# A change to a kernel

A Trainium2 kernel in Tile for eight cores. Each change is traced through the code before it is run; then its result is given, and at the end why.

## The inputs

From the reference program:

~~~python
D_MODEL = 1024
BATCH = 1
SEQ = 1024
DEPTH = 1
POOL_WINDOWS = (2, 4, 8, 16)
POOL_GROUP = D_MODEL // 8
POOL_WIDTH = POOL_GROUP * len(POOL_WINDOWS)
N_HEADS = 8
HEAD_DIM = 64
ATTN_WIDTH = N_HEADS * HEAD_DIM
KV_LATENT = 128
IDX_HEADS = 8
IDX_DIM = 64
TOPK_MAX = 256
Q_BLOCK = 128
D_FF = 4 * D_MODEL
NUM_BUCKETS = 32
MAX_DISTANCE = 128
MAX_EXACT = NUM_BUCKETS // 2
ALPHA = (2 * DEPTH) ** 0.25
BETA = (8 * DEPTH) ** -0.25
LN_EPS = 1e-5
MIX_WIDTH = POOL_WIDTH + ATTN_WIDTH
SPLIT_SIZES = (POOL_WIDTH, ATTN_WIDTH, KV_LATENT, IDX_HEADS * IDX_DIM, IDX_DIM, IDX_HEADS)
D_IN = sum(SPLIT_SIZES)
SPLIT_POINTS = tuple(int(v) for v in np.cumsum(SPLIT_SIZES)[:-1])
kernel_name = "hymba_pool_dsa_deepnorm_trunk"
_drawn_inputs = setup_float32
def setup_float32(seed: int = 0) -> dict:
    key = jax.random.key(0)
    ks = jax.random.split(key, 20)
    def nrm(k, shape, scale):
        return jax.random.normal(k, shape, jnp.float32) * scale
    L = DEPTH
    return {
        "x": nrm(ks[0], (BATCH, SEQ, D_MODEL), 1.0),
        "emb_ln_g": 1.0 + nrm(ks[1], (D_MODEL,), 0.02),
        "emb_ln_b": nrm(ks[2], (D_MODEL,), 0.02),
        "rel_bias": nrm(ks[3], (NUM_BUCKETS, N_HEADS), 0.5),
        "w_in": nrm(ks[4], (L, D_MODEL, D_IN), D_MODEL ** -0.5),
        "pool_w": nrm(ks[5], (L, len(POOL_WINDOWS), POOL_GROUP, POOL_GROUP), POOL_GROUP ** -0.5),
        "pool_scale": 1.0 + nrm(ks[6], (L, POOL_WIDTH), 0.02),
        "kv_norm_g": 1.0 + nrm(ks[7], (L, KV_LATENT), 0.02),
        "w_uk": nrm(ks[8], (L, KV_LATENT, N_HEADS, HEAD_DIM), KV_LATENT ** -0.5),
        "w_uv": nrm(ks[9], (L, KV_LATENT, N_HEADS, HEAD_DIM), KV_LATENT ** -0.5 * BETA),
        "w_o": nrm(ks[10], (L, MIX_WIDTH, D_MODEL), MIX_WIDTH ** -0.5 * BETA),
        "ln1_g": 1.0 + nrm(ks[11], (L, D_MODEL), 0.02),
        "ln1_b": nrm(ks[12], (L, D_MODEL), 0.02),
        "w_up": nrm(ks[13], (L, D_MODEL, D_FF), D_MODEL ** -0.5),
        "w_down": nrm(ks[14], (L, D_FF, D_MODEL), D_FF ** -0.5 * BETA),
        "ln2_g": 1.0 + nrm(ks[15], (L, D_MODEL), 0.02),
        "ln2_b": nrm(ks[16], (L, D_MODEL), 0.02),
    }
def setup_float32(seed=0):
    import zlib
    import numpy as np
    out = dict(_drawn_inputs(seed))
    spreads = {}
    factors = {'emb_ln_b': 2.691,
     'rel_bias': 6.246,
     'pool_scale': 8.0,
     'kv_norm_g': 8.0,
     'ln1_g': 2.713,
     'ln1_b': 2.799,
     'ln2_g': 2.853,
     'ln2_b': 2.857}
    for name, (base, spread) in spreads.items():
        noise = np.random.default_rng([zlib.crc32(name.encode()), seed]).standard_normal(out[name].shape)
        drawn = base * np.exp(spread * noise) if base else spread * noise
        out[name] = __import__('jax').numpy.asarray(drawn.astype(out[name].dtype))
    for name, factor in factors.items():
        out[name] = (out[name] * factor).astype(out[name].dtype)
    return out
def setup_inputs():
    return {k: jnp.asarray(v).astype(jnp.bfloat16) for k, v in setup_float32(0).items()}
~~~

## The kernel

This version passes the check below.

~~~python
import math
from statistics import NormalDist
import numpy as np
import concourse.bass as bass
from concourse import mybir
BF = mybir.dt.bfloat16
F16 = mybir.dt.float16
F32 = mybir.dt.float32
F32R = mybir.dt.float32r
AF = mybir.ActivationFunctionType
OP = mybir.AluOpType
NEG = -1.0e30
ALPHA = 2.0 ** 0.25
EPS = 1e-5
NIT = 7
BIG = 3.0e38
MC = 8
ID0 = MC + 8 + NIT + 3
def input_shard_spec():
    return {}
def _const_f32():
    t = np.zeros((8, 128, ID0 + 128), np.float32)
    for r in range(8):
        for q in range(128):
            pos = 64 * r + q if q < 64 else 64 * (15 - r) + (q - 64)
            n = pos + 1
            t[r, q, 0] = pos
            if n > 256:
                z = NormalDist().inv_cdf(1.0 - min(256.0 / n, 1.0 - 0.2 / n))
                t[r, q, 1] = z
                t[r, q, 4] = 1.0 / (n * max(NormalDist().pdf(z), 0.15))
            t[r, q, 2] = 0.0 if n > 256 else -2.0e29
            t[r, q, 3] = 0.0 if r == 0 else 1.0
    t[:, :, MC : MC + 8] = np.arange(8)
    t[:, :, MC + 8 : MC + 8 + NIT] = 2.0 * 0.5 ** np.arange(NIT)
    t[:, :, MC + 8 + NIT] = -0.5
    t[:, :, MC + 8 + NIT + 1] = 0.5
    t[:, :, ID0:] = np.eye(128)
    return t
def _pool_corr():
    c = np.ones((8, 1, 4, 16), np.float32)
    for g, w in enumerate((2, 4, 8, 16)):
        for t in range(16):
            c[0, 0, g, t] = w / min(t + 1, w)
    return c.reshape(8, 1, 64)
def _bucket_onehot():
    oh = np.zeros((32, 1536), np.float32)
    for j in range(1536):
        n = max(1023 - j, 0)
        if n < 16:
            b = n
        else:
            v = np.log(np.float32(n) / np.float32(16)) / np.float32(math.log(8.0)) * np.float32(16)
            b = min(16 + int(v), 31)
        oh[b, j] = 1.0
    return oh
def _bf16(a):
    import ml_dtypes
    return np.asarray(a, np.float32).astype(ml_dtypes.bfloat16)
def kernel(tc, ins, outs):
    nc = tc.nc
    out = outs[0]
    V, S, G, T = nc.vector, nc.scalar, nc.gpsimd, nc.tensor
    cf_d = nc.inline_tensor(_const_f32(), name="constf")
    corr_d = nc.inline_tensor(_pool_corr(), name="pcorr")
    oh_d = nc.inline_tensor(_bf16(_bucket_onehot()), name="bucketonehot")
    cb = np.zeros((128, 256), np.float32)
    cb[:, 0:128] = np.eye(128)
    for q in range(64):
        cb[q, 128 + 63 - q] = cb[64 + q, 128 + 127 - q] = 1.0
    cb_d = nc.inline_tensor(_bf16(cb), name="constb")
    tab_d = nc.dram_tensor("bias_tab", [8, 1536], BF)
    pid = nc.partition_id()
    grp = [list(range(8))]
    def gate(dma, trig):
        tc.add_manual_dep(
            dma.ins,
            trig.ins.name,
            mybir.DependencyInfo(mybir.DependencyClass.Sync, mybir.DependencyReason.DATA),
            reason="bulk load issued after the send",
        )
    with tc.sbuf_pool(name="cst", bufs=1) as cp, tc.sbuf_pool(name="ring", bufs=12) as rp, tc.psum_pool(
        name="ps", bufs=1
    ) as pp, tc.manual_schedule():
        def mm_bank(shape, dt=F32):
            return pp.tile(shape, dt, name="mmb", tag="mm", bufs=4)
        def sc_bank(shape, dt=F32):
            return pp.tile(shape, dt, name="scb", tag="sc", bufs=2)
        def acc_bank():
            return pp.tile([128, 512], F32, name="accb", tag="acc", bufs=2)
        def ring(shape, dt, name):
            return rp.tile(shape, dt, name=name, tag="ring", bufs=12)
        def small(name, n=1):
            return cp.tile([128, n], F32, name=name)
        x = cp.tile([128, 1024], BF, name="x", tag="xob")
        nc.sync.dma_start(out=x[0:64, :], in_=ins["x"][0, bass.ds(pid * 64, 64), :])
        nc.sync.dma_start(out=x[64:128, :], in_=ins["x"][0, bass.ds(960 - pid * 64, 64), :])
        cf = cp.tile([128, ID0 + 128], F32, name="cf")
        cbt = cp.tile([128, 256], BF, name="cbt")
        nc.scalar.dma_start(out=cf[:], in_=cf_d[bass.ds(pid, 1), :, :].rearrange("a p c -> p (a c)"))
        gcb = cp.tile([128, 2, 8], BF, name="gcb")
        nc.scalar.dma_start(out=gcb[:, 0, :], in_=ins["emb_ln_g"][:].rearrange("(k p) -> p k", p=128), allow_slow_non_contiguous=True)
        nc.scalar.dma_start(out=gcb[:, 1, :], in_=ins["emb_ln_b"][:].rearrange("(k p) -> p k", p=128), allow_slow_non_contiguous=True)
        wi = ins["w_in"][0].rearrange("(k p) n -> p k n", p=128)
        w_ik = cp.tile([128, 8, 136], BF, name="w_ik")
        w_c = cp.tile([128, 8, 128], BF, name="w_c")
        w_iq = ring([128, 8, 512], BF, "w_iq")
        nc.sync.dma_start(out=w_ik[:, :, 64:136], in_=wi[:, :, 1664:1736])
        nc.sync.dma_start(out=w_c[:], in_=wi[:, :, 1024:1152])
        nc.sync.dma_start(out=w_iq[:], in_=wi[:, :, 1152:1664])
        relb = cp.tile([32, 8], BF, name="relb")
        nc.sync.dma_start(out=relb[:], in_=ins["rel_bias"][:, :])
        ohtab = ring([128, 2, 1536], BF, "ohtab")
        oh, tab_s = ohtab[0:32, 0, :], ohtab[0:8, 1, :]
        nc.sync.dma_start(out=oh, in_=oh_d[:, :])
        kvg = cp.tile([128, 1], BF, name="kvg")
        nc.sync.dma_start(out=kvg[:], in_=ins["kv_norm_g"][0].rearrange("(p o) -> p o", o=1))
        nc.sync.dma_start(out=cbt[:], in_=cb_d[:, :])
        idf = cf[:, ID0 : ID0 + 128]
        mhalf = cf[:, MC + 8 + NIT : MC + 8 + NIT + 1]
        half = cf[:, MC + 8 + NIT + 1 : MC + 8 + NIT + 2]
        idb = cbt[:, 0:128]
        flip = cbt[:, 128:256]
        wz = cp.tile([128, 512], BF, name="wz")
        V.memset(wz[:], 0.0)
        dmy = sc_bank([128, 512])
        for i in range(11):
            T.matmul(dmy[:], wz[:, 0:128], wz[:], start=True, stop=True)
        kpi = cp.tile([128, 1024], F16, name="kpi", tag="p2", bufs=4)
        G.iota(kpi[:, 0:512], [[1, 512]], base=0, channel_multiplier=0, allow_small_or_imprecise_dtypes=True)
        G.iota(kpi[:, 512:1024], [[-64, 8], [1, 64]], base=960, channel_multiplier=0, allow_small_or_imprecise_dtypes=True)
        gcol = cp.tile([128, 2, 8], F32, name="gcol")
        G.tensor_copy(gcol[:], gcb[:])
        def rstd(mv, tagn, eps):
            ve = small("ve" + tagn)
            V.tensor_scalar(out=ve[:], in0=mv[:, 1:2], scalar1=eps, scalar2=None, op0=OP.add)
            rs = small("rs" + tagn)
            G.tensor_tensor(out=rs[:], in0=ve[:], in1=mhalf, op=OP.pow)
            return rs
        st0 = cp.tile([128, 2, 6], F32, name="st0")
        for j in range(2):
            V.bn_stats(st0[:, j, :], x[:, j * 512 : (j + 1) * 512])
        mv0 = small("mv0", 2)
        V.bn_aggr(mv0[:], st0[:].rearrange("p a b -> p (a b)"))
        rs0 = rstd(mv0, "0", EPS)
        G.tensor_copy(w_ik[:, :, 0:64], w_ik[:, :, 64:128])
        xn = cp.tile([128, 1024], F32, name="xn", tag="big4k", bufs=3)
        xt = cp.tile([128, 8, 128], F32, name="xt", tag="big4k", bufs=3)
        xTh = cp.tile([128, 8, 128], BF, name="xTh")
        xTl = cp.tile([128, 8, 128], BF, name="xTl")
        for j in range(2):
            V.tensor_scalar(
                out=xn[:, j * 512 : j * 512 + 512],
                in0=x[:, j * 512 : j * 512 + 512],
                scalar1=mv0[:, 0:1],
                scalar2=rs0[:],
                op0=OP.subtract,
                op1=OP.mult,
            )
        for j in range(2):
            pt = mm_bank([128, 4, 128])
            for k in range(4):
                T.transpose(pt[:, k, :], xn[:, (4 * j + k) * 128 : (4 * j + k + 1) * 128], idf)
            for k in range(4):
                kk = 4 * j + k
                if k == 3:
                    S.activation(xt[:, kk, :], pt[:, k, :], AF.Identity, bias=gcol[:, 1, kk : kk + 1], scale=gcol[:, 0, kk : kk + 1])
                else:
                    V.tensor_scalar(
                        out=xt[:, kk, :], in0=pt[:, k, :], scalar1=gcol[:, 0, kk : kk + 1], scalar2=gcol[:, 1, kk : kk + 1], op0=OP.mult, op1=OP.add
                    )
            S.copy(xTh[:, 4 * j : 4 * j + 4, :], xt[:, 4 * j : 4 * j + 4, :])
            (G if j == 0 else V).tensor_tensor(
                out=xTl[:, 4 * j : 4 * j + 4, :], in0=xt[:, 4 * j : 4 * j + 4, :], in1=xTh[:, 4 * j : 4 * j + 4, :], op=OP.subtract
            )
        agA = cp.tile([128, 128], F32R, name="agA")
        agC = cp.tile([128, 128], BF, name="agC")
        agU = cp.tile([128, 128], BF, name="agU")
        ad = ring([128, 2, 8, 128], F32R, "allA_diag")
        allA, diag = ad[:, 0, :, :], ad[:, 1, :, :]
        allC = cp.tile([128, 8, 128], BF, name="allC")
        allU = cp.tile([128, 8, 128], BF, name="allU")
        pik = mm_bank([128, 128])
        pc = mm_bank([128, 128])
        for k in range(8):
            T.matmul(pik[:], w_ik[:, k, 0:128], xTh[:, k, :], start=(k == 0), stop=False)
        for k in range(8):
            T.matmul(pik[:], w_ik[:, k, 0:128], xTl[:, k, :], start=False, stop=(k == 7))
        for k in range(8):
            T.matmul(pc[:], xTh[:, k, :], w_c[:, k, :], start=(k == 0), stop=(k == 7))
        S.copy(agA[:], pik[:])
        with tc.collective(replica_groups=grp, shared_outs=[allA, allC[:]], sems=2) as cc:
            rA, rC = cc.sems
            incA = cc.remote_dma_broadcast_einops(allA, agA[:], remote_sem=rA, repeat="R p f -> S p R f")
            csq = cp.tile([128, 128], F32, name="csq")
            css = small("css")
            S.activation(csq[:], pc[:], AF.Square, accum_out=css[:])
            cve = small("cve")
            V.tensor_scalar(out=cve[:], in0=css[:], scalar1=1.0 / 128, scalar2=EPS, op0=OP.mult, op1=OP.add)
            crs = small("crs")
            G.tensor_tensor(out=crs[:], in0=cve[:], in1=mhalf, op=OP.pow)
            cn = cp.tile([128, 128], F32, name="cn")
            V.tensor_scalar(out=cn[:], in0=pc[:], scalar1=crs[:], scalar2=None, op0=OP.mult)
            piw = mm_bank([128, 8])
            for k in range(8):
                T.matmul(piw[:], xTh[:, k, :], w_ik[:, k, 128:136], start=(k == 0), stop=False)
            for k in range(8):
                T.matmul(piw[:], xTl[:, k, :], w_ik[:, k, 128:136], start=False, stop=(k == 7))
            aiw = small("aiw", 8)
            siw = small("siw", 8)
            S.activation(aiw[:], piw[:], AF.Abs)
            S.activation(siw[:], piw[:], AF.Sign)
            iqT = cp.tile([128, 4, 128], F32R, name="iqT")
            for g2 in range(2):
                pq = mm_bank([128, 2, 128])
                for gg in range(2):
                    g = 2 * g2 + gg
                    for k in range(8):
                        lw = w_iq[:, k, g * 128 : (g + 1) * 128]
                        T.matmul(pq[:, gg, :], lw, xTh[:, k, :], start=(k == 0), stop=False)
                        T.matmul(pq[:, gg, :], lw, xTl[:, k, :], start=False, stop=(k == 7))
                    if g == 0:
                        pct = mm_bank([128, 128])
                        T.transpose(pct[:], cn[:], idf)
                        V.tensor_scalar(out=agC[:], in0=pct[:], scalar1=kvg[:], scalar2=None, op0=OP.mult)
                if g2 == 0:
                    S.copy(iqT[:, 2 * g2 : 2 * g2 + 2, :], pq[:])
                else:
                    V.tensor_copy(iqT[:, 2 * g2 : 2 * g2 + 2, :], pq[:])
            incC = cc.remote_dma_broadcast_einops(allC[:], agC[:], remote_sem=rC, repeat="R p f -> S p R f")
            trigC = cc.last_trigger
            cc.wait_inc(rA, incA, acquire=[allA])
            cc.wait_inc(rC, incC, acquire=[allC[:]])
        for h in range(8):
            G.tensor_scalar(out=diag[:, h, :], in0=idf, scalar1=siw[:, h : h + 1], scalar2=0.0, op0=OP.mult, op1=OP.add)
        cmask = cp.tile([128, 1024], BF, name="cmask")
        G.tensor_scalar(out=cmask[:], in0=kpi[:], scalar1=cf[:, 0:1], scalar2=NEG, op0=OP.is_gt, op1=OP.mult)
        for j in range(3):
            pb = mm_bank([128, 512])
            T.matmul(pb[0:8, :], relb[:], oh[:, j * 512 : (j + 1) * 512], start=True, stop=True)
            if j == 1:
                V.tensor_copy(tab_s[:, j * 512 : (j + 1) * 512], pb[0:8, :])
            else:
                S.copy(tab_s[:, j * 512 : (j + 1) * 512], pb[0:8, :])
        w_q = ring([128, 8, 512], BF, "w_q")
        gate(nc.sync.dma_start(out=w_q[:], in_=wi[:, :, 512:1024]), trigC)
        w_uk = cp.tile([128, 512], BF, name="w_uk")
        nc.sync.dma_start(out=w_uk[:], in_=ins["w_uk"][0].rearrange("c h d -> c (h d)"))
        nc.sync.dma_start(out=tab_d[:, :], in_=tab_s)
        w_u = ring([128, 8, 512], BF, "w_u")
        nc.sync.dma_start(out=w_u[:], in_=wi[:, :, 0:512])
        tbase = tab_d[:, :]
        biasT = []
        for g in range(2):
            bt = ring([128, 4, 1024], BF, "bias%d" % g)
            nc.sync.dma_start(
                out=bt[0:64, :, 0:512],
                in_=bass.AP(tbase.tensor, 960 + g * 4 * 1536 - pid * 64, [[1, 64], [1536, 4], [1, 512]]),
            )
            nc.sync.dma_start(
                out=bt[64:128, :, :],
                in_=bass.AP(tbase.tensor, pid * 64 + g * 4 * 1536, [[1, 64], [1536, 4], [1, 1024]]),
            )
            biasT.append(bt)
        pwt = cp.tile([128, 4, 128], BF, name="pwt")
        nc.sync.dma_start(out=pwt[:], in_=ins["pool_w"][0].rearrange("g c d -> c g d"))
        psc = cp.tile([128, 4], BF, name="psc")
        nc.sync.dma_start(out=psc[:], in_=ins["pool_scale"][0].rearrange("(g p) -> p g", p=128), allow_slow_non_contiguous=True)
        corr = cp.tile([128, 64], F32, name="corr")
        nc.sync.dma_start(out=corr[:], in_=corr_d[bass.ds(pid, 1), 0, :].partition_broadcast(128))
        w_uv = cp.tile([128, 512], BF, name="w_uv")
        nc.sync.dma_start(out=w_uv[:], in_=ins["w_uv"][0].rearrange("c h d -> c (h d)"))
        g1b = cp.tile([128, 2, 8], BF, name="g1b")
        nc.sync.dma_start(out=g1b[:, 0, :], in_=ins["ln1_g"][0].rearrange("(k p) -> p k", p=128), allow_slow_non_contiguous=True)
        nc.sync.dma_start(out=g1b[:, 1, :], in_=ins["ln1_b"][0].rearrange("(k p) -> p k", p=128), allow_slow_non_contiguous=True)
        score = [sc_bank([128, 512]) for _ in range(2)]
        units = [(hf, h) for hf in range(2) for h in range(8)]
        LAG = 2
        rls = {}
        for i in range(len(units) + LAG):
            if i < len(units):
                hf, h = units[i]
                pb = (h % 2) * 64
                pd = mm_bank([128, 512])
                T.matmul(pd[:], iqT[pb : pb + 64, h // 2, :], allA[pb : pb + 64, :, hf * 64 : hf * 64 + 64], start=True, stop=True)
                rl = cp.tile([128, 512], F32R, name="rl", tag="p2", bufs=4)
                if i % 2 == 0:
                    S.activation(rl[:], pd[:], AF.Relu, scale=aiw[:, h : h + 1])
                else:
                    V.tensor_scalar(out=rl[:], in0=pd[:], scalar1=aiw[:, h : h + 1], scalar2=0.0, op0=OP.mult, op1=OP.max)
                rls[i] = rl
            if i >= LAG:
                hf, h = units[i - LAG]
                T.matmul(score[hf][:], diag[:, h, :], rls.pop(i - LAG)[:], start=(h == 0), stop=(h == 7))
        wukT = cp.tile([128, 4, 128], BF, name="wukT")
        pw = mm_bank([128, 4, 128], BF)
        for g in range(4):
            T.transpose(pw[:, g, :], w_uk[:, g * 128 : (g + 1) * 128], idb)
        S.copy(wukT[:], pw[:])
        qT = cp.tile([128, 4, 128], BF, name="qT")
        pq = mm_bank([128, 4, 128])
        for g in range(4):
            for k in range(8):
                T.matmul(pq[:, g, :], w_q[:, k, g * 128 : (g + 1) * 128], xTh[:, k, :], start=(k == 0), stop=(k == 7))
        S.copy(qT[:], pq[:])
        qlT = cp.tile([128, 8, 128], BF, name="qlT")
        pls = [mm_bank([128, 4, 128]) for _ in range(2)]
        for h in range(8):
            pb = (h % 2) * 64
            T.matmul(pls[h % 2][:, h // 2, :], wukT[pb : pb + 64, h // 2, :], qT[pb : pb + 64, h // 2, :], start=True, stop=True)
        for e in range(2):
            S.mul(qlT[:].rearrange("p (g e) n -> p e g n", e=2)[:, e, :, :], pls[e][:], 0.125)
        uext = cp.tile([128, 4, 2, 80], BF, name="uext")
        pu = mm_bank([128, 4, 128])
        for g in range(4):
            for k in range(8):
                T.matmul(pu[:, g, :], w_u[:, k, g * 128 : (g + 1) * 128], xTh[:, k, :], start=(k == 0), stop=(k == 7))
        for g in range(4):
            S.copy(uext[:, g, :, 16:80], pu[:, g, :].rearrange("p (b t) -> p b t", b=2))
        G.tensor_copy(agU[:].rearrange("p (b g t) -> p g b t", b=2, g=4), uext[:, :, :, 64:80])
        with tc.collective(replica_groups=grp, shared_outs=[allU[:]], sems=1) as cc:
            (rU,) = cc.sems
            incU = cc.remote_dma_broadcast_einops(allU[:], agU[:], remote_sem=rU, repeat="R p f -> S p R f")
            trigU = cc.last_trigger
            cc.wait_inc(rU, incU, acquire=[allU[:]])
        Ls = [ring([128, 2, 1024], F32, "L%d" % i) for i in range(4)]
        def logits(h):
            for hf in range(2):
                pl = mm_bank([128, 512])
                T.matmul(pl[:], qlT[:, h, :], allC[:, :, hf * 64 : hf * 64 + 64], start=True, stop=False)
                bt = biasT[h // 4]
                if hf:
                    T.matmul(
                        pl[:], flip[64:128, :], bt[64:128, h % 4, 512:1024].rearrange("p (s i) -> p s i", s=8)[:, ::-1, :], start=False, stop=True
                    )
                else:
                    T.matmul(pl[:], flip, bt[:, h % 4, 0:512], start=False, stop=True)
                S.copy(Ls[h // 2][:, h % 2, hf * 512 : hf * 512 + 512], pl[:])
        sst = cp.tile([128, 2, 6], F32, name="sst")
        for hf in range(2):
            V.bn_stats(sst[:, hf, :], score[hf][:])
        smv = small("smv", 2)
        V.bn_aggr(smv[:], sst[:].rearrange("p a b -> p (a b)"))
        ssd = small("ssd")
        G.tensor_tensor(out=ssd[:], in0=smv[:, 1:2], in1=half, op=OP.pow)
        ssb = cp.tile([128, 1024], F32, name="ssb", tag="big4k", bufs=3)
        for hf in range(2):
            V.tensor_tensor(out=ssb[:, hf * 512 : hf * 512 + 512], in0=score[hf][:], in1=cmask[:, hf * 512 : hf * 512 + 512], op=OP.add)
        th = cp.tile([128, 1], F32, name="th", bufs=2)
        V.scalar_tensor_tensor(out=th[:], in0=cf[:, 1:2], scalar=ssd[:], in1=smv[:, 0:1], op0=OP.mult, op1=OP.add)
        sl = small("sl")
        G.tensor_tensor(out=sl[:], in0=ssd[:], in1=cf[:, 4:5], op=OP.mult)
        junk = cp.tile([128, 1024], BF, name="junk", tag="h2", bufs=2)
        def count(th):
            cnt = cp.tile([128, 1], F32, name="cnt", bufs=2)
            V.tensor_scalar(out=junk[:], in0=ssb[:], scalar1=th[:], scalar2=0.0, op0=OP.is_ge, op1=OP.add, accum_out=cnt[:])
            return cnt
        cnt = count(th)
        dnw = small("dnw")
        V.tensor_scalar(out=dnw[:], in0=cnt[:], scalar1=251.5, scalar2=sl[:], op0=OP.subtract, op1=OP.mult)
        th2 = cp.tile([128, 1], F32, name="th", bufs=2)
        V.tensor_tensor(out=th2[:], in0=th[:], in1=dnw[:], op=OP.add)
        th = th2
        cnt = count(th)
        hst = small("hst")
        ndw = small("ndw")
        V.tensor_scalar(out=ndw[:], in0=dnw[:], scalar1=-0.5, scalar2=None, op0=OP.mult)
        V.scalar_tensor_tensor(out=hst[:], in0=dnw[:], scalar=0.5, in1=ndw[:], op0=OP.mult, op1=OP.max)
        hst2 = small("hst2")
        V.scalar_tensor_tensor(out=hst2[:], in0=ssd[:], scalar=0.02, in1=hst[:], op0=OP.mult, op1=OP.add)
        stp = small("stp", NIT)
        V.tensor_scalar(out=stp[:], in0=cf[:, MC + 8 : MC + 8 + NIT], scalar1=hst2[:], scalar2=None, op0=OP.mult)
        for i in range(NIT):
            dl = cp.tile([128, 1], F32, name="dl", bufs=2)
            V.tensor_scalar(out=dl[:], in0=cnt[:], scalar1=251.5, scalar2=0.5, op0=OP.is_ge, op1=OP.subtract)
            th2 = cp.tile([128, 1], F32, name="th", bufs=2)
            V.scalar_tensor_tensor(out=th2[:], in0=dl[:], scalar=stp[:, i : i + 1], in1=th[:], op0=OP.mult, op1=OP.add)
            th = th2
            cnt = count(th)
        below = cp.tile([128, 1024], F32, name="below", tag="big4k", bufs=3)
        V.scalar_tensor_tensor(out=below[:], in0=junk[:], scalar=NEG, in1=ssb[:], op0=OP.mult, op1=OP.add)
        m8 = small("m8", 8)
        V.max(m8[:], below[:])
        jj = small("jj")
        V.tensor_scalar(out=jj[:], in0=cnt[:], scalar1=-1.0, scalar2=255.0, op0=OP.mult, op1=OP.add)
        V.tensor_scalar(out=jj[:], in0=jj[:], scalar1=0.0, scalar2=7.0, op0=OP.max, op1=OP.min)
        pick = small("pick", 8)
        thr = small("thr")
        V.scalar_tensor_tensor(out=pick[:], in0=cf[:, MC : MC + 8], scalar=jj[:], in1=m8[:], op0=OP.is_equal, op1=OP.mult, accum_out=thr[:])
        V.tensor_scalar(out=thr[:], in0=thr[:], scalar1=cf[:, 2:3], scalar2=-2.0e29, op0=OP.add, op1=OP.max)
        nm = cp.tile([128, 1024], BF, name="nm", tag="h2", bufs=2)
        V.tensor_scalar(out=nm[:], in0=ssb[:], scalar1=thr[:], scalar2=NEG, op0=OP.is_lt, op1=OP.mult)
        for h in range(4):
            logits(h)
        cnat = cp.tile([128, 8, 128], BF, name="cnat")
        pt = mm_bank([128, 8, 128], BF)
        for k in range(8):
            T.transpose(pt[:, k, :], allC[:, k, :], idb)
        S.copy(cnat[:], pt[:])
        for h in range(4, 8):
            logits(h)
        uflat = allU[:].rearrange("p s c -> p (s c)")
        offB = nc.s_assert_within(
            pid * 128 + 192 - (pid // 7) * 192, 0, 960, skip_runtime_bounds_check_because="pid is in 0..7: 192..960"
        )
        G.tensor_copy(
            uext[:, :, 0, 0:16],
            uflat[:, bass.ds(((pid + 7) % 8) * 128, 64)].rearrange("p (g t) -> p g t", g=4),
        )
        G.tensor_copy(uext[:, :, 1, 0:16], uflat[:, bass.ds(offB, 64)].rearrange("p (g t) -> p g t", g=4))
        G.tensor_scalar(out=uext[:, :, 0, 0:16], in0=uext[:, :, 0, 0:16], scalar1=cf[:, 3:4], scalar2=0.0, op0=OP.mult, op1=OP.add)
        wsr = cp.tile([128, 2, 4, 2, 80], F32, name="wsum")
        pooled = cp.tile([128, 4, 128], BF, name="pooled")
        pf = cp.tile([128, 2, 64], F32, name="pf")
        pscf = small("pscf", 4)
        G.tensor_scalar(out=pscf[:], in0=psc[:], scalar1=1.0 / ALPHA, scalar2=0.0, op0=OP.mult, op1=OP.add)
        cur = uext
        for g, w in enumerate((2, 4, 8, 16)):
            sft = w // 2
            nxt = wsr[:, g % 2, :, :, :]
            lo = w - 1
            for b in range(2):
                G.tensor_tensor(out=nxt[:, g:4, b, lo:80], in0=cur[:, g:4, b, lo:80], in1=cur[:, g:4, b, lo - sft : 80 - sft], op=OP.add)
            cur = nxt
            G.tensor_tensor(out=nxt[:, g, 0, 16:32], in0=nxt[:, g, 0, 16:32], in1=corr[:, g * 16 : g * 16 + 16], op=OP.mult)
            G.tensor_scalar(out=pf[:], in0=nxt[:, g, :, 16:80], scalar1=1.0 / w, scalar2=0.0, op0=OP.mult, op1=OP.add)
            G.tensor_tensor(out=pooled[:, g, :].rearrange("p (b t) -> p b t", b=2), in0=pf[:], in1=uext[:, g, :, 16:80], op=OP.subtract)
        g1c = cp.tile([128, 2, 8], F32, name="g1c")
        G.tensor_copy(g1c[:], g1b[:])
        w_o = []
        for j in range(2):
            wt = ring([128, 4, 1024], BF, "w_o%d" % j)
            d = nc.sync.dma_start(out=wt[:], in_=ins["w_o"][0].rearrange("(k p) n -> p k n", p=128)[:, 4 * j : 4 * j + 4, :])
            if j == 0:
                gate(d, trigU)
            w_o.append(wt)
        wu = []
        for f in range(8):
            wt = ring([128, 8, 512], BF, "up%d" % f)
            nc.sync.dma_start(out=wt[:], in_=ins["w_up"][0].rearrange("(k p) n -> p k n", p=128)[:, :, f * 512 : (f + 1) * 512])
            wu.append(wt)
        mixT = cp.tile([128, 8, 128], BF, name="mixT")
        mix = [acc_bank() for _ in range(2)]
        for k in range(8):
            mo = mix[k // 4][:, (k % 4) * 128 : (k % 4) * 128 + 128]
            T.matmul(mo, xTh[:, k, :], idb, start=(k % 4 == 0), stop=False)
            T.matmul(mo, xTl[:, k, :], idb, start=False, stop=False)
        po = mm_bank([128, 4, 128])
        for g in range(4):
            T.matmul(po[:, g, :], pwt[:, g, :], pooled[:, g, :], start=True, stop=True)
        for g in range(4):
            S.activation(mixT[:, g, :], po[:, g, :], AF.Copy, scale=pscf[:, g : g + 1])
        def wo(k):
            for n in range(2):
                T.matmul(mix[n][:], mixT[:, k, :], w_o[k // 4][:, k % 4, n * 512 : n * 512 + 512], start=False, stop=(k == 7))
        for k in range(4):
            wo(k)
        oT = cp.tile([128, 8, 128], BF, name="oT")
        ssum = small("ssum", 8)
        nmx = small("nmx", 8)
        rsum = small("rsum", 8)
        prs, pts, ptss, pos = {}, {}, {}, {}
        def smax(h):
            V.tensor_tensor_reduce(
                out=Ls[h // 2][:, h % 2, :], in0=Ls[h // 2][:, h % 2, :], in1=nm[:], scale=-1.0, scalar=BIG, op0=OP.add, op1=OP.min, accum_out=nmx[:, h : h + 1]
            )
        def sexp(h):
            pr = cp.tile([128, 1024], BF, name="pr", tag="p2", bufs=4)
            S.activation(
                pr[:].rearrange("p (s f i) -> p f s i", f=2, s=8),
                Ls[h // 2][:, h % 2, :].rearrange("p (f s i) -> p f s i", f=2, s=8),
                AF.Exp,
                bias=nmx[:, h : h + 1],
                scale=-1.0,
                accum_out=ssum[:, h : h + 1],
            )
            prs[h] = pr
        def strn(h):
            pt = mm_bank([128, 8, 128], BF)
            for s in range(8):
                T.transpose(pt[:, s, :], prs[h][:, s * 128 : s * 128 + 128], idb)
            pts[h] = pt
        def scopy(h):
            ptS = cp.tile([128, 8, 128], BF, name="ptS", tag="p2", bufs=4)
            V.tensor_copy(ptS[:], pts[h][:])
            ptss[h] = ptS
        def spv(h):
            po = sc_bank([128, 128])
            for s in range(8):
                T.matmul(po[:], cnat[:, s, :], ptss[h][:, s, :], start=(s == 0), stop=(s == 7))
            S.copy(oT[:, h, :], po[:])
        def post_a(pr_):
            h = 2 * pr_
            V.reciprocal(rsum[:, h : h + 2], ssum[:, h : h + 2])
            pa = sc_bank([128, 128])
            for e in range(2):
                T.matmul(pa[:, e * 64 : e * 64 + 64], oT[:, h + e, :], w_uv[:, (h + e) * 64 : (h + e) * 64 + 64], start=True, stop=True)
            an = cp.tile([128, 128], BF, name="an", bufs=2)
            for e in range(2):
                V.tensor_scalar(
                    out=an[:, e * 64 : e * 64 + 64], in0=pa[:, e * 64 : e * 64 + 64], scalar1=rsum[:, h + e : h + e + 1], scalar2=1.0 / ALPHA, op0=OP.mult, op1=OP.mult
                )
            return an
        def post_b(pr_, an):
            pt = mm_bank([128, 128], BF)
            T.transpose(pt[:], an[:], idb)
            V.tensor_copy(mixT[:, 4 + pr_, :], pt[:])
            wo(4 + pr_)
        smax(0)
        smax(1)
        sexp(0)
        strn(0)
        ans = {}
        for h in range(8):
            if h + 2 < 8:
                smax(h + 2)
            if h + 1 < 8:
                sexp(h + 1)
                strn(h + 1)
            scopy(h)
            spv(h)
            if h % 2 == 1:
                ans[h // 2] = post_a(h // 2)
            elif h >= 2:
                post_b(h // 2 - 1, ans[h // 2 - 1])
        post_b(3, ans[3])
        wd = []
        for f in range(8):
            wt = ring([128, 4, 1024], BF, "dn%d" % f)
            nc.sync.dma_start(out=wt[:], in_=ins["w_down"][0].rearrange("(f p) n -> p f n", p=128)[:, 4 * f : 4 * f + 4, :])
            wd.append(wt)
            if f == 1:
                gb = {}
                for nme in ("ln2_g", "ln2_b"):
                    gb[nme] = cp.tile([128, 1024], BF, name=nme)
                    nc.sync.dma_start(out=gb[nme][:], in_=ins[nme][0].partition_broadcast(128))
        def acc_stats(acc, tagn):
            st = cp.tile([128, 2, 6], F32, name="st" + tagn)
            for j in range(2):
                V.bn_stats(st[:, j, :], acc[j][:])
            mv = small("mv" + tagn, 2)
            V.bn_aggr(mv[:], st[:].rearrange("p a b -> p (a b)"))
            rs = rstd(mv, tagn, EPS / ALPHA**2)
            nmr = small("nmr" + tagn)
            V.scalar_tensor_tensor(out=nmr[:], in0=mv[:, 0:1], scalar=-1.0, in1=rs[:], op0=OP.mult, op1=OP.mult)
            return mv, rs, nmr
        mv1, rs1, nmr1 = acc_stats(mix, "1")
        x1n = cp.tile([128, 1024], BF, name="x1n", tag="h2", bufs=2)
        x1T = cp.tile([128, 8, 128], BF, name="x1T")
        V.tensor_scalar(out=x1n[:, 0:512], in0=mix[0][:], scalar1=mv1[:, 0:1], scalar2=rs1[:], op0=OP.subtract, op1=OP.mult)
        S.activation(x1n[:, 512:1024], mix[1][:], AF.Identity, bias=nmr1[:], scale=rs1[:])
        for j in range(2):
            pt = mm_bank([128, 4, 128], BF)
            for k in range(4):
                T.transpose(pt[:, k, :], x1n[:, (4 * j + k) * 128 : (4 * j + k + 1) * 128], idb)
            for k in range(4):
                kk = 4 * j + k
                if k % 2 == 0:
                    V.tensor_scalar(out=x1T[:, kk, :], in0=pt[:, k, :], scalar1=g1c[:, 0, kk : kk + 1], scalar2=g1c[:, 1, kk : kk + 1], op0=OP.mult, op1=OP.add)
                else:
                    S.activation(x1T[:, kk, :], pt[:, k, :], AF.Identity, bias=g1c[:, 1, kk : kk + 1], scale=g1c[:, 0, kk : kk + 1])
        hT = cp.tile([128, 32, 128], BF, name="hT")
        for f4 in range(8):
            ph = mm_bank([128, 4, 128])
            for f in range(4):
                for k in range(8):
                    T.matmul(ph[:, f, :], wu[f4][:, k, f * 128 : f * 128 + 128], x1T[:, k, :], start=(k == 0), stop=(k == 7))
            hr = cp.tile([128, 4, 128], F32, name="hr", tag="p2", bufs=4)
            S.activation(hr[:], ph[:], AF.Relu, scale=ALPHA**-0.5)
            V.tensor_tensor(out=hT[:, f4 * 4 : f4 * 4 + 4, :], in0=hr[:], in1=hr[:], op=OP.mult)
        acc = [acc_bank() for _ in range(2)]
        for k in range(8):
            T.matmul(acc[k // 4][:, (k % 4) * 128 : (k % 4) * 128 + 128], x1T[:, k, :], idb, start=(k % 4 == 0), stop=False)
        for f in range(32):
            for n in range(2):
                T.matmul(acc[n][:], hT[:, f, :], wd[f // 4][:, f % 4, n * 512 : n * 512 + 512], start=False, stop=(f == 31))
        mv2, rs2, nmr2 = acc_stats(acc, "2")
        ob = cp.tile([128, 1024], BF, name="ob", tag="xob")
        y = cp.tile([128, 1024], F32, name="y", tag="big4k", bufs=3)
        S.activation(y[:, 512:1024], acc[1][:], AF.Identity, bias=nmr2[:], scale=rs2[:])
        V.scalar_tensor_tensor(out=y[:, 0:512], in0=acc[0][:], scalar=mv2[:, 0:1], in1=gb["ln2_g"][:, 0:512], op0=OP.subtract, op1=OP.mult)
        V.scalar_tensor_tensor(out=ob[:, 0:512], in0=y[:, 0:512], scalar=rs2[:], in1=gb["ln2_b"][:, 0:512], op0=OP.mult, op1=OP.add)
        ev = [ring([128, 8, 512], BF, "every%d" % j) for j in range(2)]
        with tc.collective(replica_groups=grp, shared_outs=[e[:] for e in ev], sems=2) as cc:
            incs = [cc.remote_dma_broadcast_einops(ev[0][:], ob[:, 0:512], remote_sem=cc.sems[0], repeat="R p f -> S p R f")]
            V.tensor_tensor(out=y[:, 512:1024], in0=y[:, 512:1024], in1=gb["ln2_g"][:, 512:1024], op=OP.mult)
            V.tensor_tensor(out=ob[:, 512:1024], in0=y[:, 512:1024], in1=gb["ln2_b"][:, 512:1024], op=OP.add)
            incs.append(cc.remote_dma_broadcast_einops(ev[1][:], ob[:, 512:1024], remote_sem=cc.sems[1], repeat="R p f -> S p R f"))
            for j in range(2):
                cc.wait_inc(cc.sems[j], incs[j], acquire=[ev[j][:]])
        for j in range(2):
            sl_ = slice(j * 512, j * 512 + 512)
            nc.sync.dma_start(out=out[0, 0:512, sl_].rearrange("(s i) d -> i s d", i=64), in_=ev[j][0:64, :, :])
            nc.scalar.dma_start(out=out[0, 512:1024, sl_].rearrange("(s i) d -> i s d", i=64)[:, ::-1, :], in_=ev[j][64:128, :, :])
~~~

## The check

Each version is built for the chip and then run in the instruction-level simulator with its race detector on. The run must end, and the outputs must be finite and agree with the reference within bounds. A version can fail by a data race, a semaphore race, a deadlock, NaN or inf, wrong values, a read of memory that it has not written, or a refusal by the build. The simulator fills memory that was never written with NaN and refuses most reads of bytes that still belong to an earlier tile. Tile gives a tile its slot at its first write; tiles of one tag take their slots in the order in which the code first writes them, while other ready work may be reordered; a deadlock over slots is found when the kernel is built. The race detector takes semaphore waits and drains, with what follows from them, as order. Queue order serves between TensorE's matmuls and transposes, except in the row-tile case below; on another engine it does not order a compute instruction's write after an earlier compute instruction's read, whatever the distance. It also counts as data races, when nothing orders them, two engines on one PSUM bank and 32-partition quadrant, reads included; two matmuls from different row tiles of one tiling mode into one bank and quadrant; and two Pool instructions in which different Q7 cores both read or both write the same 16 partitions, the cores being counted from each operand's start partition. A wait on an engine's compute instruction covers its earlier compute instructions. Most reads of SBUF or PSUM bytes last written under another tensor's name are refused, padding included.

## Change 1, to the kernel above

~~~diff
--- before.py
+++ after.py
@@ -12,7 +12,8 @@
 NEG = -1.0e30
 ALPHA = 2.0 ** 0.25
 EPS = 1e-5
-NIT = 7
+DAMP = (1.0, 0.8, 0.6, 0.4, 0.3, 0.3)
+NIT = len(DAMP)
 BIG = 3.0e38
 MC = 8
 ID0 = MC + 8 + NIT + 3
@@ -28,11 +29,10 @@
             if n > 256:
                 z = NormalDist().inv_cdf(1.0 - min(256.0 / n, 1.0 - 0.2 / n))
                 t[r, q, 1] = z
-                t[r, q, 4] = 1.0 / (n * max(NormalDist().pdf(z), 0.15))
+                t[r, q, MC + 8 : MC + 8 + NIT] = np.array(DAMP) / (n * max(NormalDist().pdf(z), 0.15))
             t[r, q, 2] = 0.0 if n > 256 else -2.0e29
             t[r, q, 3] = 0.0 if r == 0 else 1.0
     t[:, :, MC : MC + 8] = np.arange(8)
-    t[:, :, MC + 8 : MC + 8 + NIT] = 2.0 * 0.5 ** np.arange(NIT)
     t[:, :, MC + 8 + NIT] = -0.5
     t[:, :, MC + 8 + NIT + 1] = 0.5
     t[:, :, ID0:] = np.eye(128)
@@ -123,9 +123,11 @@
         flip = cbt[:, 128:256]
         wz = cp.tile([128, 512], BF, name="wz")
         V.memset(wz[:], 0.0)
-        dmy = sc_bank([128, 512])
-        for i in range(11):
-            T.matmul(dmy[:], wz[:, 0:128], wz[:], start=True, stop=True)
+        def warm(n, src=None):
+            d = mm_bank([128, 512])
+            for _ in range(n):
+                T.matmul(d[:], wz[:, 0:128], (wz if src is None else src)[:, 0:512], start=True, stop=True)
+        warm(20)
         kpi = cp.tile([128, 1024], F16, name="kpi", tag="p2", bufs=4)
         G.iota(kpi[:, 0:512], [[1, 512]], base=0, channel_multiplier=0, allow_small_or_imprecise_dtypes=True)
         G.iota(kpi[:, 512:1024], [[-64, 8], [1, 64]], base=960, channel_multiplier=0, allow_small_or_imprecise_dtypes=True)
@@ -161,6 +163,7 @@
             pt = mm_bank([128, 4, 128])
             for k in range(4):
                 T.transpose(pt[:, k, :], xn[:, (4 * j + k) * 128 : (4 * j + k + 1) * 128], idf)
+            warm(4)
             for k in range(4):
                 kk = 4 * j + k
                 if k == 3:
@@ -275,23 +278,23 @@
         nc.sync.dma_start(out=g1b[:, 1, :], in_=ins["ln1_b"][0].rearrange("(k p) -> p k", p=128), allow_slow_non_contiguous=True)
         score = [sc_bank([128, 512]) for _ in range(2)]
         units = [(hf, h) for hf in range(2) for h in range(8)]
-        LAG = 2
         rls = {}
-        for i in range(len(units) + LAG):
-            if i < len(units):
-                hf, h = units[i]
-                pb = (h % 2) * 64
-                pd = mm_bank([128, 512])
-                T.matmul(pd[:], iqT[pb : pb + 64, h // 2, :], allA[pb : pb + 64, :, hf * 64 : hf * 64 + 64], start=True, stop=True)
-                rl = cp.tile([128, 512], F32R, name="rl", tag="p2", bufs=4)
-                if i % 2 == 0:
-                    S.activation(rl[:], pd[:], AF.Relu, scale=aiw[:, h : h + 1])
-                else:
-                    V.tensor_scalar(out=rl[:], in0=pd[:], scalar1=aiw[:, h : h + 1], scalar2=0.0, op0=OP.mult, op1=OP.max)
-                rls[i] = rl
-            if i >= LAG:
-                hf, h = units[i - LAG]
-                T.matmul(score[hf][:], diag[:, h, :], rls.pop(i - LAG)[:], start=(h == 0), stop=(h == 7))
+        for i in range(0, len(units) + 2, 2):
+            for e in range(2):
+                if i < len(units):
+                    hf, h = units[i + e]
+                    pd = mm_bank([128, 512])
+                    T.matmul(pd[:], iqT[e * 64 : e * 64 + 64, h // 2, :], allA[e * 64 : e * 64 + 64, :, hf * 64 : hf * 64 + 64], start=True, stop=True)
+                    rl = cp.tile([128, 512], F32R, name="rl", tag="p2", bufs=4)
+                    if e == 0:
+                        S.activation(rl[:], pd[:], AF.Relu, scale=aiw[:, h : h + 1])
+                    else:
+                        V.tensor_scalar(out=rl[:], in0=pd[:], scalar1=aiw[:, h : h + 1], scalar2=0.0, op0=OP.mult, op1=OP.max)
+                    rls[i + e] = rl
+            for e in range(2):
+                if i >= 2:
+                    hf, h = units[i - 2 + e]
+                    T.matmul(score[hf][:], diag[:, h, :], rls.pop(i - 2 + e)[:], start=(h == 0), stop=(h == 7))
         wukT = cp.tile([128, 4, 128], BF, name="wukT")
         pw = mm_bank([128, 4, 128], BF)
         for g in range(4):
@@ -317,12 +320,6 @@
                 T.matmul(pu[:, g, :], w_u[:, k, g * 128 : (g + 1) * 128], xTh[:, k, :], start=(k == 0), stop=(k == 7))
         for g in range(4):
             S.copy(uext[:, g, :, 16:80], pu[:, g, :].rearrange("p (b t) -> p b t", b=2))
-        G.tensor_copy(agU[:].rearrange("p (b g t) -> p g b t", b=2, g=4), uext[:, :, :, 64:80])
-        with tc.collective(replica_groups=grp, shared_outs=[allU[:]], sems=1) as cc:
-            (rU,) = cc.sems
-            incU = cc.remote_dma_broadcast_einops(allU[:], agU[:], remote_sem=rU, repeat="R p f -> S p R f")
-            trigU = cc.last_trigger
-            cc.wait_inc(rU, incU, acquire=[allU[:]])
         Ls = [ring([128, 2, 1024], F32, "L%d" % i) for i in range(4)]
         def logits(h):
             for hf in range(2):
@@ -336,6 +333,14 @@
                 else:
                     T.matmul(pl[:], flip, bt[:, h % 4, 0:512], start=False, stop=True)
                 S.copy(Ls[h // 2][:, h % 2, hf * 512 : hf * 512 + 512], pl[:])
+        trig = {}
+        def tails():
+            S.copy(agU[:].rearrange("p (b g t) -> p g b t", b=2, g=4), uext[:, :, :, 64:80])
+            with tc.collective(replica_groups=grp, shared_outs=[allU[:]], sems=1) as cc:
+                (rU,) = cc.sems
+                incU = cc.remote_dma_broadcast_einops(allU[:], agU[:], remote_sem=rU, repeat="R p f -> S p R f")
+                trig["U"] = cc.last_trigger
+                cc.wait_inc(rU, incU, acquire=[allU[:]])
         sst = cp.tile([128, 2, 6], F32, name="sst")
         for hf in range(2):
             V.bn_stats(sst[:, hf, :], score[hf][:])
@@ -348,35 +353,24 @@
             V.tensor_tensor(out=ssb[:, hf * 512 : hf * 512 + 512], in0=score[hf][:], in1=cmask[:, hf * 512 : hf * 512 + 512], op=OP.add)
         th = cp.tile([128, 1], F32, name="th", bufs=2)
         V.scalar_tensor_tensor(out=th[:], in0=cf[:, 1:2], scalar=ssd[:], in1=smv[:, 0:1], op0=OP.mult, op1=OP.add)
-        sl = small("sl")
-        G.tensor_tensor(out=sl[:], in0=ssd[:], in1=cf[:, 4:5], op=OP.mult)
+        slk = small("slk", NIT)
+        G.tensor_scalar(out=slk[:], in0=cf[:, MC + 8 : MC + 8 + NIT], scalar1=ssd[:], scalar2=0.0, op0=OP.mult, op1=OP.add)
+        off = small("off", NIT)
+        G.tensor_scalar(out=off[:], in0=slk[:], scalar1=-251.5, scalar2=0.0, op0=OP.mult, op1=OP.add)
         junk = cp.tile([128, 1024], BF, name="junk", tag="h2", bufs=2)
         def count(th):
             cnt = cp.tile([128, 1], F32, name="cnt", bufs=2)
             V.tensor_scalar(out=junk[:], in0=ssb[:], scalar1=th[:], scalar2=0.0, op0=OP.is_ge, op1=OP.add, accum_out=cnt[:])
             return cnt
         cnt = count(th)
-        dnw = small("dnw")
-        V.tensor_scalar(out=dnw[:], in0=cnt[:], scalar1=251.5, scalar2=sl[:], op0=OP.subtract, op1=OP.mult)
-        th2 = cp.tile([128, 1], F32, name="th", bufs=2)
-        V.tensor_tensor(out=th2[:], in0=th[:], in1=dnw[:], op=OP.add)
-        th = th2
-        cnt = count(th)
-        hst = small("hst")
-        ndw = small("ndw")
-        V.tensor_scalar(out=ndw[:], in0=dnw[:], scalar1=-0.5, scalar2=None, op0=OP.mult)
-        V.scalar_tensor_tensor(out=hst[:], in0=dnw[:], scalar=0.5, in1=ndw[:], op0=OP.mult, op1=OP.max)
-        hst2 = small("hst2")
-        V.scalar_tensor_tensor(out=hst2[:], in0=ssd[:], scalar=0.02, in1=hst[:], op0=OP.mult, op1=OP.add)
-        stp = small("stp", NIT)
-        V.tensor_scalar(out=stp[:], in0=cf[:, MC + 8 : MC + 8 + NIT], scalar1=hst2[:], scalar2=None, op0=OP.mult)
         for i in range(NIT):
-            dl = cp.tile([128, 1], F32, name="dl", bufs=2)
-            V.tensor_scalar(out=dl[:], in0=cnt[:], scalar1=251.5, scalar2=0.5, op0=OP.is_ge, op1=OP.subtract)
-            th2 = cp.tile([128, 1], F32, name="th", bufs=2)
-            V.scalar_tensor_tensor(out=th2[:], in0=dl[:], scalar=stp[:, i : i + 1], in1=th[:], op0=OP.mult, op1=OP.add)
-            th = th2
+            base = cp.tile([128, 1], F32, name="base", bufs=2)
+            G.tensor_tensor(out=base[:], in0=th[:], in1=off[:, i : i + 1], op=OP.add)
+            th = cp.tile([128, 1], F32, name="th", bufs=2)
+            V.tensor_scalar(out=th[:], in0=cnt[:], scalar1=slk[:, i : i + 1], scalar2=base[:], op0=OP.mult, op1=OP.add)
             cnt = count(th)
+            if i == 2:
+                tails()
         below = cp.tile([128, 1024], F32, name="below", tag="big4k", bufs=3)
         V.scalar_tensor_tensor(out=below[:], in0=junk[:], scalar=NEG, in1=ssb[:], op0=OP.mult, op1=OP.add)
         m8 = small("m8", 8)
@@ -430,14 +424,14 @@
         w_o = []
         for j in range(2):
             wt = ring([128, 4, 1024], BF, "w_o%d" % j)
-            d = nc.sync.dma_start(out=wt[:], in_=ins["w_o"][0].rearrange("(k p) n -> p k n", p=128)[:, 4 * j : 4 * j + 4, :])
-            if j == 0:
-                gate(d, trigU)
+            nc.sync.dma_start(out=wt[:], in_=ins["w_o"][0].rearrange("(k p) n -> p k n", p=128)[:, 4 * j : 4 * j + 4, :])
             w_o.append(wt)
         wu = []
         for f in range(8):
             wt = ring([128, 8, 512], BF, "up%d" % f)
-            nc.sync.dma_start(out=wt[:], in_=ins["w_up"][0].rearrange("(k p) n -> p k n", p=128)[:, :, f * 512 : (f + 1) * 512])
+            d = nc.sync.dma_start(out=wt[:], in_=ins["w_up"][0].rearrange("(k p) n -> p k n", p=128)[:, :, f * 512 : (f + 1) * 512])
+            if f == 0:
+                gate(d, trig["U"])
             wu.append(wt)
         mixT = cp.tile([128, 8, 128], BF, name="mixT")
         mix = [acc_bank() for _ in range(2)]
@@ -445,16 +439,17 @@
             mo = mix[k // 4][:, (k % 4) * 128 : (k % 4) * 128 + 128]
             T.matmul(mo, xTh[:, k, :], idb, start=(k % 4 == 0), stop=False)
             T.matmul(mo, xTl[:, k, :], idb, start=False, stop=False)
-        po = mm_bank([128, 4, 128])
-        for g in range(4):
-            T.matmul(po[:, g, :], pwt[:, g, :], pooled[:, g, :], start=True, stop=True)
-        for g in range(4):
-            S.activation(mixT[:, g, :], po[:, g, :], AF.Copy, scale=pscf[:, g : g + 1])
         def wo(k):
             for n in range(2):
                 T.matmul(mix[n][:], mixT[:, k, :], w_o[k // 4][:, k % 4, n * 512 : n * 512 + 512], start=False, stop=(k == 7))
-        for k in range(4):
-            wo(k)
+        def pool_out():
+            po = mm_bank([128, 4, 128])
+            for g in range(4):
+                T.matmul(po[:, g, :], pwt[:, g, :], pooled[:, g, :], start=True, stop=True)
+            for g in range(4):
+                S.activation(mixT[:, g, :], po[:, g, :], AF.Copy, scale=pscf[:, g : g + 1])
+            for k in range(4):
+                wo(k)
         oT = cp.tile([128, 8, 128], BF, name="oT")
         ssum = small("ssum", 8)
         nmx = small("nmx", 8)
@@ -492,20 +487,20 @@
         def post_a(pr_):
             h = 2 * pr_
             V.reciprocal(rsum[:, h : h + 2], ssum[:, h : h + 2])
+            G.tensor_scalar(out=rsum[:, h : h + 2], in0=rsum[:, h : h + 2], scalar1=1.0 / ALPHA, scalar2=0.0, op0=OP.mult, op1=OP.add)
             pa = sc_bank([128, 128])
             for e in range(2):
                 T.matmul(pa[:, e * 64 : e * 64 + 64], oT[:, h + e, :], w_uv[:, (h + e) * 64 : (h + e) * 64 + 64], start=True, stop=True)
             an = cp.tile([128, 128], BF, name="an", bufs=2)
             for e in range(2):
-                V.tensor_scalar(
-                    out=an[:, e * 64 : e * 64 + 64], in0=pa[:, e * 64 : e * 64 + 64], scalar1=rsum[:, h + e : h + e + 1], scalar2=1.0 / ALPHA, op0=OP.mult, op1=OP.mult
-                )
+                S.activation(an[:, e * 64 : e * 64 + 64], pa[:, e * 64 : e * 64 + 64], AF.Copy, scale=rsum[:, h + e : h + e + 1])
             return an
         def post_b(pr_, an):
             pt = mm_bank([128, 128], BF)
             T.transpose(pt[:], an[:], idb)
-            V.tensor_copy(mixT[:, 4 + pr_, :], pt[:])
+            S.copy(mixT[:, 4 + pr_, :], pt[:])
             wo(4 + pr_)
+        warm(12, below)
         smax(0)
         smax(1)
         sexp(0)
@@ -521,6 +516,9 @@
             spv(h)
             if h % 2 == 1:
                 ans[h // 2] = post_a(h // 2)
+            elif h == 4:
+                post_b(1, ans[1])
+                pool_out()
             elif h >= 2:
                 post_b(h // 2 - 1, ans[h // 2 - 1])
         post_b(3, ans[3])
~~~

### Trace

**1. The hunks, in order.**
- `NIT` falls from 7 to `len(DAMP)` = 6, so `ID0` = 8+8+6+3 = 25. Columns 16..21 of `cf` now hold per-row damped slopes.
- `dmy` on tag `sc` becomes `warm(n, src)` on tag `mm`: 20 matmuls, then 4 in each of two transpose trips.
- The score loop goes in pairs (tags `mm`, `p2`, `sc`).
- The `agU` copy and its collective move into `tails()`, on ScalarE, called at `i == 2`.
- The threshold search uses `slk`, `off` and `base` on GpSimd.
- The gate moves from `w_o0` to `up0`.
- `pool_out()` is deferred to `h == 4`.
- `post_a` scales `rsum` on GpSimd and writes `an` on ScalarE; `post_b` copies on ScalarE.
- `warm(12, below)` precedes `smax(0)`.

**2. Constants.** `mhalf` is column 8+8+6 = 22 and holds -0.5. `half` is column 23. The identity occupies 25..152 of a 153-wide tile. `j*` values 0..7 stay at 8..15. Column 4 is no longer written, and its only reader, `sl`, is gone. Rows with n ≤ 256 keep zeros in 16..21. The indices agree.

**3. PSUM tags.** Does moving warm-up onto `mm` starve it? Order of first writes: `d`, `pt0`, `d`, `pt1`, `d`, `pik`, `pc`, and so on over four banks. A `d` has no reader, so it is free when its last matmul ends. `pik` takes a bank whose `pt1` or `d` ends without needing `pik`. Total banks are 4+2+2 = 8. With `dmy` removed, `score[0]` and `score[1]` are the first `sc` tiles. Nothing circular appears here.

**4. Paired score loop.** At i=0: `rl0`, `rl1`, no score matmul. At i=2: `rl2`, `rl3`, then scores 0 and 1 pop `rl0`, `rl1`. At i=4: `rl4` takes a slot of `p2` with four slots; `kpi` had slot 0, so `rl0..rl2` take 1..3, `rl3` takes 0 after `cmask` has read `kpi`, and `rl4` takes slot 1 after score 0. At i=16 only scores 14 and 15 run. Head parity equals `e`, so `iqT` and `allA` use the same 64 rows as before. The two row tiles of a pair write two different `mm` banks, and each later user of a bank follows that bank's reader. `start=(h == 0)` and `stop=(h == 7)` still meet each half in order.

**5. Threshold search.** `slk[:, i] = damp*slope*ssd`, `off = -251.5*slk`, so `base + cnt*slk = th + slk*(cnt-251.5)`. The sign is right, since a high count raises the threshold. First trip: `base` reads the initial `th`, and the new `th` takes the other of two slots. In trip 2 (the third), `base` reads the previous `th`, and the new `th` waits for the readers of the one two back. Those readers, `count` and an earlier `base`, are already issued. With a density ratio r the leftover error is the product of (1 - d·r): 0 at r=1; about 0.12 at r=0.5; about -0.004 in magnitude at r=2. The exact pick tolerates counts 248..255. Rows just past n = 256, where 0.15 floors the density, converge slower; a count outside by a few swaps only keys nearest the threshold. Whether that exceeds the unseen bounds is open, but it looks unlikely.

**6. Tails.** `S.copy(agU...)` reads `uext` columns 64..79, written by earlier ScalarE copies of `uext[:, g, :, 16:80]`. The output view is (g, b, t), as before. All eight cores send at the same place, and the wait needs only those sends. `allU` is read by GpSimd after `logits(4..7)`, later in the code than the wait. `trig["U"]` is filled at `i == 2`, before `gate(d, trig["U"])`. `w_o0` has ring slot 12 for itself, `w_o1` reuses `w_iq`'s, and `up0` reuses `ohtab`'s. The order of ring writes is unchanged.

**7. Pool output.** Accumulation into `mix` becomes k = 4 at h=2, 5 then 0..3 at h=4, 6 at h=6, 7 at the end. `stop=(k == 7)` remains last, and the `start` matmuls of `xTh` come before all. `mixT[:, 0:4]` is written inside `pool_out` before its `wo`. GpSimd finishes `pooled` before the `post_a` scalings queued after it, so no engine waits on a later instruction of its own.

**8. `post_a`.** VectorE writes `rsum`, GpSimd rescales the same two columns in place, ScalarE reads them as a pointer scale with `AF.Copy`, the form already used for `pscf`. SBUF operands for GpSimd; `pa` is read by ScalarE, which has PSUM access. Both `pa` matmuls precede both reads. The 1/ALPHA factor is kept once.

**9. `warm(12, below)`.** Who writes `below`? VectorE fills all 1024 columns, and the slot passes to `y` only later, so the bytes are owned and finite: down to about -2e30, times zero weights gives zero. `d` is never read. Is the operand pair legal? `below` is `F32`; the stationary `wz[:, 0:128]` is `BF`. The call becomes `T.matmul(d[:], wz[:, 0:128], below[:, 0:512], ...)`: bf16 stationary against a four-byte fp32 moving operand.

**10. The same call against every other matmul.** Pairs elsewhere: `iqT`/`allA` F32R with F32R, `diag`/`rl` F32R with F32R, `xn`/`idf` and `cn`/`idf` F32 with F32, the rest bf16 with bf16. None mixes widths. Bass separates the weight path: `ldweights` is "not fp32/fp32r — matmul loads those itself", so the fp32 mode takes its own weights as fp32 while a bf16 stationary takes the ordinary load. One matmul cannot plainly be in both modes. The Trainium skill does not say outright that a mixed pair is refused, so this stays a strong likelihood.

**11. Weighing.** Slots, banks, semaphores and reads close. The one operand pair with no consistent form is `wz` with `below`, and it would be met at build, ahead of any numeric doubt from step 5. The forecast is a refusal by the build over mixed fp32 and bf16 matmul operands.

Verdict before the run: the build refuses it (chance of passing: 24 in 100).

### Result

The version was refused by the build.

~~~text
AssertionError: matmul: lhsT has dtype dt.bfloat16 and rhs dt.float32; when either input is float32 or float32r both must have the same dtype (the compiler back end fails NEFF generation with NCC_IBIR034 "Mixing of 32-bit and non-32-bit Matmult inputs not supported"); tensor_copy one operand into a tile of the other's dtype
~~~

## Trying a fix

Steps 9 and 10 found it: the message's lhsT dt.bfloat16 is `wz[:, 0:128]`, its rhs dt.float32 is `below[:, 0:512]`, in `warm(12, below)`. A repair can take a late-written bf16 source; `junk` fits, written by the last `count` directly before `below`. The other `warm` calls use `wz` twice.

~~~diff
--- before.py
+++ after.py
@@ -501,5 +501,5 @@
             S.copy(mixT[:, 4 + pr_, :], pt[:])
             wo(4 + pr_)
-        warm(12, below)
+        warm(12, junk)
         smax(0)
         smax(1)
~~~

Both operands become bf16. `junk` is fully written with zeros and ones, and `x1n`, the next tile able to take its slot, comes later in the code and must wait for this read. No bank or tile is added. The remaining risk lies in what the refusal hid: the damped search with six steps may leave some row's count outside 248..255, and the moved collective has not run yet. Both look sound on reading, so a pass is likely. Chance of passing: 83 in 100.

The patched version passed the check.

The pass confirms that the mixed pair was the only fault the check found, and that the damped search and the moved collective hold there; the patched version was not run on a chip. The patch cures the fault. All twelve matmuls stay, but they now wait on the last `count` and no longer on `below`. `nm`, also `BF`, was another possible source. A late-written source is needed only to keep these matmuls behind the search; `warm(12)`, with `wz` on both sides, would satisfy the dtype rule as well. No run tested any hunk alone.

## Why change 1 failed

The deciding rule is the one stated in the build's message: a matmul with a 32-bit float input needs both inputs in one dtype, and discarding the product does not exempt it. Before the change the warm-up matmuls took `wz` on both sides, so their dtypes agreed. With `src`, one side follows the caller's tile while the other stays `wz`, and `warm(12, below)` is the only call that passes a `src`.

On a chip. The build refuses this version, so no program exists and nothing reaches a chip.

The trace in hindsight. The forecast was right. Step 9 decided it by reading the two dtypes, and step 10 isolated the call; its likelihood that a mixed pair is refused is now a stated rule of the build.

Steps 3 and 9 are false in details that do not touch the forecast. Step 9 says `below` goes "down to about -2e30". A masked entry is near -1e30, far under `th`, so its `junk` is 0 and nothing is added; an entry with `junk` of 1 holds an ordinary score plus -1e30. The floor is about -1e30. With slots taken in turn, as step 4 takes them, two more details are off. `big4k` has three slots, first written by `xn`, `xt`, `ssb`, `below` and `y`, so `below` takes the slot of `xn` and `y` that of `xt`, not that of `below`. In step 3, `pik` is the sixth tile over four `mm` banks and so takes the bank of `pt0`, not that of `pt1` or of a `d`; `pt0` does not need `pik` either, so that step's conclusion stands.

The open doubt of step 5, whether six damped steps suffice, is settled for the simulator's check: the patched version keeps them and passes. No further fault was named.

To carry over. When a helper gains an optional operand, compare the dtype of each caller's tile with the operand that the helper fixes. A matmul with one float32 or float32r input needs the other to have the same dtype, even if its result is discarded.
